# Expert dot products in the last stage: one row in sixteen moved from the vector engine to GpSimd and the scalar engine, with the scalar engine's one-hot loop unrolled

A Trainium2 kernel in raw Bass, reviewed for correctness before it was run.

## The reference

~~~python
import jax, jax.numpy as jnp
from jax import lax
import numpy as np
D_MODEL = 2048
BATCH = 1
SEQ = 256
DEPTH = 1
GRID_W = 64
MIX_WIDTH = D_MODEL
CONV_WIDTH = MIX_WIDTH // 2
NA_HEADS = 16
NA_HEAD_DIM = (MIX_WIDTH - CONV_WIDTH) // NA_HEADS
NA_WIDTH = NA_HEADS * NA_HEAD_DIM
CONV_KERNEL = 31
WIN_ROWS_MAX = 8
WIN_COLS = 16
D_FF = 4 * D_MODEL
IN_COLS = 2 * CONV_WIDTH + 3 * NA_WIDTH
RMS_EPS = 1e-6
LN_EPS = 1e-5
NEG_INF = -1e30
def rms_norm(x, g):
    xf = x.astype(jnp.float32)
    y = xf * lax.rsqrt(jnp.mean(xf * xf, axis=-1, keepdims=True) + RMS_EPS)
    return (y * g.astype(jnp.float32)).astype(x.dtype)
def layer_norm(x, g, b):
    xf = x.astype(jnp.float32)
    mu = jnp.mean(xf, axis=-1, keepdims=True)
    xc = xf - mu
    var = jnp.mean(xc * xc, axis=-1, keepdims=True)
    y = xc * lax.rsqrt(var + LN_EPS) * g.astype(jnp.float32) + b.astype(jnp.float32)
    return y.astype(x.dtype)
def conformer_conv_group(a, gate, w_dw, b_dw, ln_g, ln_b):
    u = a * jax.nn.sigmoid(gate)
    u = lax.conv_general_dilated(
        u, w_dw[:, None, :].astype(u.dtype),
        window_strides=(1,),
        padding=[(CONV_KERNEL // 2, CONV_KERNEL // 2)],
        dimension_numbers=("NWC", "WIO", "NWC"),
        feature_group_count=CONV_WIDTH,
    ) + b_dw.astype(u.dtype)
    return jax.nn.silu(layer_norm(u, ln_g, ln_b))
def neighbourhood_attention_group(q, k, v, rpb):
    B, T, _ = q.shape
    rows = T // GRID_W
    kr = min(WIN_ROWS_MAX, rows)
    r = np.arange(rows)
    c = np.arange(GRID_W)
    row_start = np.clip(r - kr // 2, 0, rows - kr)
    row_idx = row_start[:, None] + np.arange(kr)[None, :]
    col_start = np.clip(c - WIN_COLS // 2, 0, GRID_W - WIN_COLS)
    col_mask = (c[None, :] >= col_start[:, None]) & (c[None, :] < col_start[:, None] + WIN_COLS)
    dr = row_idx - r[:, None] + (WIN_ROWS_MAX - 1)
    dc = np.clip(c[None, :] - c[:, None], -(WIN_COLS - 1), WIN_COLS - 1) + (WIN_COLS - 1)
    bias = rpb[:, dr[:, None, :, None], dc[None, :, None, :]].astype(jnp.float32)
    def to_grid(t):
        return t.reshape(B, rows, GRID_W, NA_HEADS, NA_HEAD_DIM)
    qg, kg, vg = to_grid(q), to_grid(k), to_grid(v)
    k_rows = kg[:, row_idx]
    v_rows = vg[:, row_idx]
    s = jnp.einsum("brwhd,brkvhd->bhrwkv", qg, k_rows,
                   preferred_element_type=jnp.float32) * (NA_HEAD_DIM ** -0.5)
    s = jnp.where(col_mask[:, None, :], s + bias, NEG_INF)
    p = jax.nn.softmax(s.reshape(B, NA_HEADS, rows, GRID_W, kr * GRID_W), axis=-1)
    p = p.reshape(s.shape).astype(v.dtype)
    o = jnp.einsum("bhrwkv,brkvhd->brwhd", p, v_rows)
    return o.reshape(B, T, NA_WIDTH)
def first_inputs(seed: int = 0) -> dict:
    key = jax.random.key(seed)
    ks = jax.random.split(key, 16)
    f32 = jnp.float32
    x = jax.random.normal(ks[0], (BATCH, SEQ, D_MODEL), f32)
    w_in = jax.random.normal(ks[1], (DEPTH, D_MODEL, IN_COLS), f32) * D_MODEL ** -0.5
    w_dw = jax.random.normal(ks[2], (DEPTH, CONV_KERNEL, CONV_WIDTH), f32) * CONV_KERNEL ** -0.5
    b_dw = jax.random.normal(ks[3], (DEPTH, CONV_WIDTH), f32) * 0.01
    conv_ln_g = 1.0 + 0.05 * jax.random.normal(ks[4], (DEPTH, CONV_WIDTH), f32)
    conv_ln_b = 0.01 * jax.random.normal(ks[5], (DEPTH, CONV_WIDTH), f32)
    rpb = 0.02 * jax.random.normal(ks[6], (DEPTH, NA_HEADS, 2 * WIN_ROWS_MAX - 1, 2 * WIN_COLS - 1), f32)
    w_out = jax.random.normal(ks[7], (DEPTH, MIX_WIDTH, D_MODEL), f32) * MIX_WIDTH ** -0.5
    w_up = jax.random.normal(ks[8], (DEPTH, D_MODEL, D_FF), f32) * D_MODEL ** -0.5
    w_down = jax.random.normal(ks[9], (DEPTH, D_FF, D_MODEL), f32) * D_FF ** -0.5
    pre_mix_g = 1.0 + 0.05 * jax.random.normal(ks[10], (DEPTH, D_MODEL), f32)
    post_mix_g = 1.0 + 0.05 * jax.random.normal(ks[11], (DEPTH, D_MODEL), f32)
    pre_mlp_g = 1.0 + 0.05 * jax.random.normal(ks[12], (DEPTH, D_MODEL), f32)
    post_mlp_g = 1.0 + 0.05 * jax.random.normal(ks[13], (DEPTH, D_MODEL), f32)
    return {"x": x, "w_in": w_in, "w_dw": w_dw, "b_dw": b_dw, "conv_ln_g": conv_ln_g,
            "conv_ln_b": conv_ln_b, "rpb": rpb, "w_out": w_out, "w_up": w_up, "w_down": w_down,
            "pre_mix_g": pre_mix_g, "post_mix_g": post_mix_g, "pre_mlp_g": pre_mlp_g,
            "post_mlp_g": post_mlp_g}
def first_block(x, w_in, w_dw, b_dw, conv_ln_g, conv_ln_b, rpb, w_out, w_up, w_down,
              pre_mix_g, post_mix_g, pre_mlp_g, post_mlp_g):
    splits = [CONV_WIDTH, 2 * CONV_WIDTH, 2 * CONV_WIDTH + NA_WIDTH, 2 * CONV_WIDTH + 2 * NA_WIDTH]
    for l in range(DEPTH):
        h = rms_norm(x, pre_mix_g[l])
        proj = h @ w_in[l]
        a, gate, q, k, v = jnp.split(proj, splits, axis=-1)
        yc = conformer_conv_group(a, gate, w_dw[l], b_dw[l], conv_ln_g[l], conv_ln_b[l])
        ya = neighbourhood_attention_group(q, k, v, rpb[l])
        mix = jnp.concatenate([yc, ya], axis=-1) @ w_out[l]
        x = x + rms_norm(mix, post_mix_g[l])
        h = rms_norm(x, pre_mlp_g[l])
        f = jnp.square(jax.nn.relu(h @ w_up[l])) @ w_down[l]
        x = x + rms_norm(f, post_mlp_g[l])
    return x
MLA_HEADS = 16
Q_LORA = 512
KV_LORA = 512
QK_NOPE = 128
QK_ROPE = 64
V_HEAD = 128
QK_HEAD = QK_NOPE + QK_ROPE
ROPE_THETA = 10000.0
Q_BLOCK = 128
SGU_WIDTH = D_MODEL
SGU_GROUPS = 8
SGU_GROUP_DIM = SGU_WIDTH // SGU_GROUPS
CHUNK = 128
PEER_HEADS = 8
N_KEYS = 128
N_EXPERTS = N_KEYS * N_KEYS
PEER_TOPK = 16
KEY_DIM = 128
TOKEN_BLOCK = 128
EPS = 1e-6
OFF_CQ = Q_LORA
OFF_CKV = OFF_CQ + KV_LORA
OFF_KPE = OFF_CKV + QK_ROPE
OFF_SGU = OFF_KPE + 2 * SGU_WIDTH
IN_COLS_2 = OFF_SGU + 2 * D_MODEL
def rmsnorm(x, g):
    xf = x.astype(jnp.float32)
    r = lax.rsqrt(jnp.mean(xf * xf, axis=-1, keepdims=True) + EPS)
    return (xf * r).astype(x.dtype) * g
def layernorm(x, g, b):
    xf = x.astype(jnp.float32)
    mu = jnp.mean(xf, axis=-1, keepdims=True)
    var = jnp.mean(jnp.square(xf - mu), axis=-1, keepdims=True)
    return ((xf - mu) * lax.rsqrt(var + EPS)).astype(x.dtype) * g + b
def rope(x, positions):
    d = x.shape[-1]
    freqs = ROPE_THETA ** (-jnp.arange(0, d, 2, dtype=jnp.float32) / d)
    ang = positions.astype(jnp.float32)[..., None] * freqs
    cos = jnp.cos(ang)[:, :, None, :].astype(x.dtype)
    sin = jnp.sin(ang)[:, :, None, :].astype(x.dtype)
    x1, x2 = x[..., : d // 2], x[..., d // 2 :]
    return jnp.concatenate([x1 * cos - x2 * sin, x1 * sin + x2 * cos], axis=-1)
def causal_block_attention(q, k, v):
    B, S, H, Dq = q.shape
    Dv = v.shape[-1]
    nb = S // Q_BLOCK
    qb = q.reshape(B, nb, Q_BLOCK, H, Dq).transpose(1, 0, 2, 3, 4)
    key_pos = jnp.arange(S)
    scale = Dq ** -0.5
    def one_block(args):
        q_blk, blk = args
        s = jnp.einsum("bqhd,bkhd->bhqk", q_blk, k).astype(jnp.float32) * scale
        q_pos = blk * Q_BLOCK + jnp.arange(Q_BLOCK)
        mask = q_pos[:, None] >= key_pos[None, :]
        s = jnp.where(mask[None, None], s, -jnp.inf)
        p = jax.nn.softmax(s, axis=-1).astype(v.dtype)
        return jnp.einsum("bhqk,bkhd->bqhd", p, v)
    o = lax.map(one_block, (qb, jnp.arange(nb)))
    return o.transpose(1, 0, 2, 3, 4).reshape(B, S, H * Dv)
def mla_branch(c_q, c_kv, k_pe, positions, g_q_a, w_uq, g_kv_a, w_ukv):
    B, S, _ = c_q.shape
    q = jnp.einsum("bsr,rhd->bshd", rmsnorm(c_q, g_q_a), w_uq)
    q = jnp.concatenate([q[..., :QK_NOPE], rope(q[..., QK_NOPE:], positions)], axis=-1)
    kv = jnp.einsum("bsr,rhd->bshd", rmsnorm(c_kv, g_kv_a), w_ukv)
    k_nope, v = kv[..., :QK_NOPE], kv[..., QK_NOPE:]
    k_pe = rope(k_pe[:, :, None, :], positions)
    k = jnp.concatenate([k_nope, jnp.broadcast_to(k_pe, (B, S, MLA_HEADS, QK_ROPE))], axis=-1)
    return causal_block_attention(q, k, v)
def sgu_branch(z, ln_g, ln_b, w_spatial, b_spatial):
    z = jax.nn.gelu(z)
    u, v = z[..., :SGU_WIDTH], z[..., SGU_WIDTH:]
    v = layernorm(v, ln_g, ln_b)
    B, S, _ = v.shape
    vg = v.reshape(B, S // CHUNK, CHUNK, SGU_GROUPS, SGU_GROUP_DIM)
    w = w_spatial * jnp.tril(jnp.ones((CHUNK, CHUNK), dtype=w_spatial.dtype))[None]
    mixed = jnp.einsum("gts,bcsgd->bctgd", w, vg) + b_spatial.T[None, None, :, :, None]
    return u * mixed.reshape(B, S, SGU_WIDTH)
def peer_ffn(h, w_pq, peer_keys, peer_u, peer_v):
    B, S, D = h.shape
    q = jnp.einsum("bsd,dhk->bshk", h, w_pq).reshape(B, S, PEER_HEADS, 2, KEY_DIM)
    sub = jnp.einsum("bshpk,hpnk->bshpn", q, peer_keys).astype(jnp.float32)
    s, i = lax.top_k(sub, PEER_TOPK)
    cand = (s[..., 0, :, None] + s[..., 1, None, :]).reshape(B, S, PEER_HEADS, PEER_TOPK * PEER_TOPK)
    cidx = (i[..., 0, :, None] * N_KEYS + i[..., 1, None, :]).reshape(B, S, PEER_HEADS, PEER_TOPK * PEER_TOPK)
    top_s, pos = lax.top_k(cand, PEER_TOPK)
    idx = jnp.take_along_axis(cidx, pos, axis=-1)
    gate = jax.nn.softmax(top_s, axis=-1).astype(h.dtype)
    nt = (B * S) // TOKEN_BLOCK
    hb = h.reshape(nt, TOKEN_BLOCK, D)
    ib = idx.reshape(nt, TOKEN_BLOCK, PEER_HEADS, PEER_TOPK)
    gb = gate.reshape(nt, TOKEN_BLOCK, PEER_HEADS, PEER_TOPK)
    def one_block(args):
        x_blk, i_blk, g_blk = args
        u = jnp.take(peer_u, i_blk, axis=0)
        a = jax.nn.gelu(jnp.einsum("td,thkd->thk", x_blk, u)) * g_blk
        v = jnp.take(peer_v, i_blk, axis=0)
        return jnp.einsum("thk,thkd->td", a, v)
    return lax.map(one_block, (hb, ib, gb)).reshape(B, S, D)
def second_inputs(seed: int = 0) -> dict:
    key = jax.random.key(seed)
    ks = jax.random.split(key, 24)
    f32 = jnp.float32
    nrm = lambda k, shape, scale: jax.random.normal(k, shape, f32) * scale
    gain = lambda k, shape: 1.0 + 0.05 * jax.random.normal(k, shape, f32)
    L = DEPTH
    x = jax.random.normal(ks[0], (BATCH, SEQ, D_MODEL), f32)
    offsets = jax.random.randint(ks[1], (BATCH, 1), 0, 4096, dtype=jnp.int32)
    positions = offsets + jnp.arange(SEQ, dtype=jnp.int32)[None, :]
    return {
        "x": x,
        "positions": positions,
        "g_norm1": gain(ks[2], (L, D_MODEL)),
        "w_in": nrm(ks[3], (L, D_MODEL, IN_COLS_2), D_MODEL ** -0.5),
        "g_q_a": gain(ks[4], (L, Q_LORA)),
        "w_uq": nrm(ks[5], (L, Q_LORA, MLA_HEADS, QK_HEAD), Q_LORA ** -0.5),
        "g_kv_a": gain(ks[6], (L, KV_LORA)),
        "w_ukv": nrm(ks[7], (L, KV_LORA, MLA_HEADS, QK_NOPE + V_HEAD), KV_LORA ** -0.5),
        "sgu_ln_g": gain(ks[8], (L, SGU_WIDTH)),
        "sgu_ln_b": nrm(ks[9], (L, SGU_WIDTH), 0.02),
        "w_spatial": nrm(ks[10], (L, SGU_GROUPS, CHUNK, CHUNK), CHUNK ** -0.5),
        "b_spatial": gain(ks[11], (L, SGU_GROUPS, CHUNK)),
        "b_gate": nrm(ks[12], (L, 2 * D_MODEL), 0.01),
        "w_out": nrm(ks[13], (L, D_MODEL, D_MODEL), D_MODEL ** -0.5),
        "g_norm2": gain(ks[14], (L, D_MODEL)),
        "w_peer_q": nrm(ks[15], (L, D_MODEL, PEER_HEADS, 2 * KEY_DIM), D_MODEL ** -0.5),
        "peer_keys": nrm(ks[16], (L, PEER_HEADS, 2, N_KEYS, KEY_DIM), KEY_DIM ** -0.5),
        "peer_u": nrm(ks[17], (L, N_EXPERTS, D_MODEL), D_MODEL ** -0.5),
        "peer_v": nrm(ks[18], (L, N_EXPERTS, D_MODEL), PEER_HEADS ** -0.5),
        "g_final": gain(ks[19], (D_MODEL,)),
    }
def second_block(x, positions, g_norm1, w_in, g_q_a, w_uq, g_kv_a, w_ukv, sgu_ln_g, sgu_ln_b,
              w_spatial, b_spatial, b_gate, w_out, g_norm2, w_peer_q, peer_keys, peer_u,
              peer_v, g_final):
    for l in range(DEPTH):
        h = rmsnorm(x, g_norm1[l])
        proj = h @ w_in[l]
        c_q = proj[..., :OFF_CQ]
        c_kv = proj[..., OFF_CQ:OFF_CKV]
        k_pe = proj[..., OFF_CKV:OFF_KPE]
        z_sgu = proj[..., OFF_KPE:OFF_SGU]
        gates = jax.nn.sigmoid(proj[..., OFF_SGU:] + b_gate[l])
        o_a = mla_branch(c_q, c_kv, k_pe, positions, g_q_a[l], w_uq[l], g_kv_a[l], w_ukv[l])
        o_b = sgu_branch(z_sgu, sgu_ln_g[l], sgu_ln_b[l], w_spatial[l], b_spatial[l])
        merged = gates[..., :D_MODEL] * o_a + gates[..., D_MODEL:] * o_b
        x = x + merged @ w_out[l]
        h2 = rmsnorm(x, g_norm2[l])
        x = x + peer_ffn(h2, w_peer_q[l], peer_keys[l], peer_u[l], peer_v[l])
    return rmsnorm(x, g_final)
def setup_inputs(seed=0):
    out = dict(first_inputs(seed))
    for name, value in second_inputs(seed + 1).items():
        if name != "x":
            out[name + "_2"] = value
    return out
def reference(
    x, w_in, w_dw, b_dw, conv_ln_g, conv_ln_b, rpb, w_out, w_up, w_down, pre_mix_g, post_mix_g,
    pre_mlp_g, post_mlp_g, positions_2, g_norm1_2, w_in_2, g_q_a_2, w_uq_2, g_kv_a_2, w_ukv_2,
    sgu_ln_g_2, sgu_ln_b_2, w_spatial_2, b_spatial_2, b_gate_2, w_out_2, g_norm2_2, w_peer_q_2,
    peer_keys_2, peer_u_2, peer_v_2, g_final_2,
):
    x = first_block(
        x, w_in, w_dw, b_dw, conv_ln_g, conv_ln_b, rpb, w_out, w_up, w_down, pre_mix_g,
        post_mix_g, pre_mlp_g, post_mlp_g,
    )
    return second_block(
        x, positions_2, g_norm1_2, w_in_2, g_q_a_2, w_uq_2, g_kv_a_2, w_ukv_2, sgu_ln_g_2,
        sgu_ln_b_2, w_spatial_2, b_spatial_2, b_gate_2, w_out_2, g_norm2_2, w_peer_q_2,
        peer_keys_2, peer_u_2, peer_v_2, g_final_2,
    )
_drawn_inputs = setup_inputs
def setup_inputs(seed=0):
    import zlib
    import numpy as np
    out = dict(_drawn_inputs(seed))
    spreads = {}
    factors = {'b_dw': 3.148,
     'conv_ln_b': 4.581,
     'rpb': 6.706,
     'g_norm1_2': 2.685,
     'g_q_a_2': 8.0,
     'g_kv_a_2': 5.564,
     'sgu_ln_g_2': 5.312,
     'sgu_ln_b_2': 26.381,
     'b_spatial_2': 3.853,
     'b_gate_2': 22.818,
     'g_norm2_2': 8.0}
    for name, (base, spread) in spreads.items():
        noise = np.random.default_rng([zlib.crc32(name.encode()), seed]).standard_normal(out[name].shape)
        drawn = base * np.exp(spread * noise) if base else spread * noise
        out[name] = __import__('jax').numpy.asarray(drawn.astype(out[name].dtype))
    for name, factor in factors.items():
        out[name] = (out[name] * factor).astype(out[name].dtype)
    return out
~~~

## The kernel before

This version passed the check below.

Parts that the change does not touch are left out, as marked.

~~~python
from contextlib import ExitStack
import concourse.bass as bass
import numpy as np
from concourse import mybir
F32 = mybir.dt.float32
F32R = mybir.dt.float32r
I32 = mybir.dt.int32
U32 = mybir.dt.uint32
ACT = mybir.ActivationFunctionType
ALU = mybir.AluOpType
AX = mybir.AxisListType
P = 128
T = 256
NH = T // P
D = 2048
DC = D // P
CW = D // 2
CC = CW // P
TAPS = 31
PADT = T + TAPS - 1
HEADS, HD = 16, 64
GRID_W, WR, WC = 64, 8, 16
ROWS = T // GRID_W
FF = 4 * D
QUARTERS = FF // D
LORA, NOPE, ROPE, VH = 512, 128, 64, 128
QK = NOPE + ROPE
LC = LORA // P
GROUPS, GD = 8, 256
PH, NKEYS, TOPK = 8, 128, 16
PICKS = PH * TOPK
RING = 4
KPE_W = 256
GR = 8
NEG = -1e30
C_ID, C_NA, C_CAUSAL, C_TRIL, C_FREQ, C_IOTA = 0, 128, 384, 512, 640, 672
C_KEPT = 688
C_ALL = 800
VECS = [("pre_mix_g", DC), ("pre_mlp_g", DC), ("g_norm1_2", DC), ("g_norm2_2", DC), ("conv_ln_g", CC),
        ("conv_ln_b", CC), ("b_dw", CC), ("g_q_a_2", LC), ("g_kv_a_2", LC), ("b_spatial_2", GROUPS)]
VEC_AT = {}
# ... lines 42 to 45 left out
VEC_ROWS = _at
# ... lines 47 to 72 left out
class Core:
    def __init__(self, nc, ctx):
# ... lines 75 to 79 left out
        def sem(name):
            return ctx.enter_context(nc.semaphore(name))
# ... lines 82 to 92 left out
        self.ps = ctx.enter_context(nc.psum_tensor("ps", [P, 8, 512], F32))
# ... lines 94 to 111 left out
    def new(self, *names):
        self.stage += 1
        sems = [self.nc.alloc_semaphore(f"{n}_{self.stage}") for n in names]
        self.past += sems
        return sems
    def clear_semaphores(self):
# ... lines 118 to 126 left out
        for s in self.past:
            self.nc.release_semaphore(s)
# ... lines 129 to 326 left out
def first_norm_stage(core, gain_name, scratch):
    nc, x = core.nc, core.x
    NQ, W = 4, D // 4
    with ExitStack() as local:
# ... lines 331 to 339 left out
        def _(act):
            for q in range(NQ):
                act_part(act, 4 * q, 4 * q + 4)
                for half in range(NH):
                    n = NQ * half + q
                    nc.scalar.activation(squares[:, (n % 4) * W:(n % 4 + 1) * W], x[:, half, q * W:(q + 1) * W], ACT.Square,
                                         accum_out=parts[:, n:n + 1]).then_inc(x_sums, 1)
                    if half == 0:
                        act.wait_ge(x_sums, 2 * q + 1)
# ... lines 349 to 358 left out
        def _(pe):
            pe_part(pe)
def branch_stage(core, block, w, gain_row, gains, nexts, gained, junk):
    nc, base, outs = core.nc, core.tiles, core.outs
    split, core.ahead = core.ahead, 1
# ... lines 364 to 404 left out
    def _(dve):
        def scale(t):
            dve.wait_ge(core.slabs_used, (t + base) * RING + (RING + 2))
            nc.vector.tensor_tensor(gained[:, 0, cols(t)], bank(t, 0), gains[:, cols(t)], ALU.mult).then_inc(scaled, 1)
# ... lines 409 to 421 left out
    return core.outs_free, (3 + outs) * 2 + 6
def residual_tile_stage(core, block, gained, gained_when, eps, gain_name, junk, nexts=None, evacuate=None, next_w=512):
    nc, base, outs, x = core.nc, core.tiles, core.outs, core.x
    core.ahead = 1
# ... lines 426 to 473 left out
    def _(act):
        def high(q):
            for c in range(4 * q, 4 * q + 4):
                act.wait_ge(x_turned, c + 1)
                nc.scalar.activation(core.th[:, c, :], bank(c), ACT.Copy, scale=gain(c)).then_inc(x_high, 1)
        def squares(q):
            act.wait_ge(x_ready, 2 * q + 2)
            for half in range(NH):
                if q:
                    act.wait_ge(x_sums, 2 * q - 1 + half)
                nc.scalar.activation(junk[:, half, :], x[:, half, cols(q)], ACT.Square,
                                     accum_out=parts_x[:, 4 * half + q:4 * half + q + 1]).then_inc(x_sums, 1)
        act.wait_ge(mean_ready, 1)
        nc.scalar.activation(tmp, ms, ACT.Sqrt).then_inc(rooted, 1)
# ... lines 488 to 537 left out
    core.outs += 1
def setup_stage(core, ins, first, turned_taps):
    nc = core.nc
    with ExitStack() as local:
# ... lines 542 to 555 left out
        def _(pe):
            pe.wait_ge(const_in, 16)
            pe.wait_ge(rows_in, 16 * len(VECS))
            nc.tensor.transpose(core.ps[:, 0, 0:VEC_ROWS], rows[:], core.ident[0:VEC_ROWS, 0:VEC_ROWS]).then_inc(turned, 1)
            pe.wait_ge(taps_in, 16)
            for c in range(CC):
# ... lines 562 to 565 left out
        def _(act):
            for name, n in VECS:
                at = VEC_AT[name]
                src = ins[name][0]
                if len(src.shape) == 1:
                    src = src.rearrange("(c p) -> c p", p=P)
                act.dma_start(rows[at:at + n, :], src).then_inc(rows_in, 16)
            act.dma_start(taps[:], ins["w_dw"][0]).then_inc(taps_in, 16)
        @block.vector
# ... lines 575 to 582 left out
def gated_stage(core, glu, ut):
    nc = core.nc
    with ExitStack() as local:
# ... lines 586 to 601 left out
        @block.gpsimd
        def _(pool):
            nc.gpsimd.memset(ut[:, :, 0:side], 0.0).then_inc(pads, 1)
            nc.gpsimd.memset(ut[:, :, side + T:], 0.0).then_inc(pads, 1)
        @block.tensor
        def _(pe):
# ... lines 608 to 615 left out
def conv_norm_stage(core, conv, xc, sq, stat, scratch):
    nc = core.nc
    flat = "p c t -> p (c t)"
    with ExitStack() as local:
# ... lines 620 to 626 left out
        @block.gpsimd
        def _(pool):
            nc.gpsimd.memset(ones[:], 1.0 / CW).then_inc(ones_in, 1)
        @block.tensor
        def _(pe):
# ... lines 632 to 678 left out
def turn_stage(core, src, chunks, out_for):
    nc = core.nc
    with ExitStack() as local:
# ... lines 682 to 699 left out
        def _(dve):
            for c in range(1, chunks, 2):
                dve.wait_ge(turned, c + 1)
                nc.vector.tensor_copy(out_for(c), core.ps[:, 4 + c % 4, 0:T]).then_inc(odd_read, 1)
def attention_stage(core, heads, scale, spans, mask, products, v_of, vw, out, scratch, turn=None):
    nc = core.nc
    width = sum(n for _, n in spans)
    blocks = [(half, k) for half, (_, n) in enumerate(spans) for k in range(n // P)]
    with ExitStack() as local:
# ... lines 709 to 761 left out
        def _(act):
            for i in range(heads + lead):
# ... lines 764 to 770 left out
                if 0 <= h < heads:
# ... lines 772 to 774 left out
                    for half, (at, n) in enumerate(spans):
                        nc.scalar.activation(p[:, h % 2, at:at + n], s[:, h % 2, at:at + n], ACT.Exp,
                                             bias=peak[:, h % 2, half:half + 1],
                                             accum_out=total[:, h, half:half + 1]).then_inc(exps, 1)
        @block.vector
        def _(dve):
            for i in rounds:
# ... lines 782 to 811 left out
                if 0 <= h < heads:
                    dve.wait_ge(mixed, h + 1)
                    dve.wait_ge(summed, h + 1)
                    for half in range(NH):
                        nc.vector.tensor_scalar(out[:, half, h * vw:(h + 1) * vw],
                                                core.ps[:, 4 + h % 2, half * vw:(half + 1) * vw],
                                                inverse[:, h, half:half + 1], None, ALU.mult).then_inc(normed, 1)
def split_stage(core, src, chunks, hi, lo, scale=None):
    nc = core.nc
    with ExitStack() as local:
# ... lines 822 to 828 left out
def mlp_stage(core, block, w_up, w_down, gain_row, gains, total, gained, nexts, scratch, junk):
# ... lines 830 to 833 left out
    NT = D // 512
# ... lines 835 to 839 left out
    with ExitStack() as local:
# ... lines 841 to 862 left out
        def _(pe):
            def turn(q, n):
                pe.wait_ge(squared, q * (2 * NT) + 2 * n + 2)
                pe.wait_ge(f_low, q * (2 * NT) + 2 * n + 2)
                for half in range(NH):
# ... lines 868 to 870 left out
                    last.then_inc(turned, 1)
            def quarter(q, first):
                for n in range(first, 2 * NT):
                    tile = q * (2 * NT) + (base + n)
# ... lines 875 to 886 left out
        def _(act):
            def read_out(q, n):
                tile = q * (2 * NT) + (base + n)
                act.wait_ge(core.slabs_used, tile * RING + (RING + 2))
                for half in range(NH):
                    nc.scalar.activation(relu[:, n % 2, half, :], core.ps[:, 2 * (n % 2) + half, :],
                                         ACT.Relu, scale=core.factor[:, half:half + 1]).then_inc(core.outs_free, 1)
            def high(q, n):
                for half in range(NH):
# ... lines 896 to 898 left out
            def square(n):
                act.wait_ge(core.outs_free, (LAST * (2 * NT) + outs + NT + n) * 2 + 6)
                for half in range(NH):
                    if n:
                        act.wait_ge(summed, 2 * n - 1 + half)
                    nc.scalar.activation(junk[:, half, :], total[:, half, n * 512:(n + 1) * 512], ACT.Square,
                                         accum_out=parts[:, 4 * half + n:4 * half + n + 1]).then_inc(summed, 1)
            def quarter(q, done, last=False):
                for n in range(2 * NT):
# ... lines 908 to 923 left out
        @block.gpsimd
        def _(pool):
            nc.gpsimd.memset(total[:], 0.0).then_inc(cleared, 1)
            with pool.Fori(0, QUARTERS) as q:
                for n in range(NT):
                    pool.wait_ge(core.outs_free, (q * (2 * NT) + (outs + n)) * 2 + 6)
                    for half in range(NH):
                        r = relu[:, n % 2, half, :]
                        nc.gpsimd.tensor_tensor(square[:, n % 2, half, :], r, r, ALU.mult).then_inc(squared, 1)
        @block.vector
        def _(dve):
# ... lines 935 to 941 left out
            def low(q, n):
                for half in range(NH):
                    dve.wait_ge(f_high, q * (2 * NT) + 2 * n + half + 1)
                    o = (slice(None), slice(4 * n, 4 * n + 4), slice(half * P, (half + 1) * P))
                    nc.vector.tensor_tensor(fl[o], core.ps[:, 4 + half, :].rearrange("p (j t) -> p j t", j=4),
                                            fh[o].bitcast(F32), ALU.subtract).then_inc(f_low, 1)
            def scale(n):
                dve.wait_ge(core.outs_free, (LAST * (2 * NT) + outs + NT + n) * 2 + 6)
                for half in range(NH):
# ... lines 951 to 989 left out
def rotate(nc, step, x1, x2, cos, sin, t1, t2):
# ... lines 991 to 996 left out
    step(tt(x2, x2, t1, ALU.add))
def latent_hooks(core, lat, ch, cl, kr, cos, sin, positions, junk, few):
    nc = core.nc
    two_pi = 6.283185307179586
# ... lines 1001 to 1023 left out
    def by_scalar(act, slab):
        if slab < 2:
            act.wait_ge(core.outs_free, outs * 2 + 4)
            for j in (2 * slab, 2 * slab + 1):
                nc.scalar.activation(squares[:, j, :], latent(j), ACT.Square, accum_out=ms[:, j:j + 1]).then_inc(sums, 1)
        if slab == 2:
            act.wait_ge(mean_ready, 1)
            nc.scalar.activation(tmp, ms, ACT.Sqrt).then_inc(rooted, 1)
        if 7 <= slab < 11:
            for c in (2 * slab - 14, 2 * slab - 13):
                act.wait_ge(turned, c + 1)
                nc.scalar.activation(ch[:, c, :], bank(c), ACT.Copy, scale=core.v("g_q_a_2", c)).then_inc(high, 1)
        if slab == 11:
            act.wait_ge(angles, 1)
# ... lines 1038 to 1099 left out
UQ_W = 384
# ... lines 1101 to 1151 left out
def sgu_hooks(core, u, v, w, g_rows, b_rows, w_in, g_in, b_in, scratch):
# ... lines 1153 to 1180 left out
    def by_scalar(act, slab):
        if slab == 0:
            act.wait_ge(core.outs_free, outs * 2 + 4)
            nc.scalar.activation(junk[:], v[:, 0, :], ACT.Identity, accum_out=mean[:, 0:1]).then_inc(sums, 1)
        if slab in (2, 3):
            act.wait_ge(sums, slab - 1)
            act.wait_ge(centred, slab - 1)
            nc.scalar.activation(junk[:], v[:, slab - 2, :], ACT.Square, accum_out=ms[:, slab - 2:slab - 1]).then_inc(sums, 1)
        if slab == 4:
            act.wait_ge(mean_ready, 1)
# ... lines 1191 to 1242 left out
def gates_and_heads_stage(core, source, b_gate, q, kv, kr, cos, sin, masks, ob, nexts, scratch, few):
# ... lines 1244 to 1251 left out
    with ExitStack() as local:
# ... lines 1253 to 1333 left out
        def _(act):
            def step(k):
# ... lines 1336 to 1342 left out
                if 0 <= h < HEADS:
                    act.wait_ge(peaked, h + 1)
                    for half, (at, m) in enumerate(spans):
                        nc.scalar.activation(s[:, at:at + m], s[:, at:at + m], ACT.Exp, bias=peak[:, half:half + 1],
                                             accum_out=total[:, h, half:half + 1]).then_inc(exps, 1)
                h = k - 3
                if 0 <= h < HEADS:
                    act.wait_ge(inverted, h + 1)
                    act.wait_ge(qr_copied, min(k + 1, HEADS))
                    for half in range(NH):
                        nc.scalar.activation(key(h, half), core.ps[:, 7, half * VH:(half + 1) * VH], ACT.Copy,
                                             scale=inverse[:, h, half:half + 1]).then_inc(normed, 1)
            def open_gates(t):
                act.wait_ge(core.outs_free, (t + outs) * 2 + 6)
# ... lines 1357 to 1365 left out
        @block.gpsimd
        def _(pool):
            nc.gpsimd.memset(masks[:, P:2 * P], 0.0).then_inc(masks_made, 1)
            for b in (0, 2):
                nc.gpsimd.tensor_copy(masks[:, b * P:(b + 1) * P], core.const[:, C_CAUSAL:C_CAUSAL + P]).then_inc(masks_made, 1)
        @block.vector
        def _(dve):
# ... lines 1373 to 1458 left out
def experts_of_pairs(core, dve, step, u, sub, b):
# ... lines 1460 to 1467 left out
    step.all(v.scalar_tensor_tensor(out=b.expert_f[:], in0=b.keys_of[:, 0, where], scalar=float(NKEYS),
                                    in1=b.keys_of[:, 1, where], op0=ALU.mult, op1=ALU.add))
    v.tensor_copy(b.index[:, where], b.expert_f[:]).then_inc(b.picked, 1)
class Named:
    pass
PICK_PARTS = (best_keys, best_pairs, experts_of_pairs)
EARLY_UNITS = 4
PICK_DOTS = 232
def gather_row(nc, p, n, peer_u):
    nc.gpsimd.indirect_dma_start(
        p.rows[:, n % GR, :], None, peer_u, bass.IndirectOffsetOnAxis(ap=p.index[:, n:n + 1], axis=0)
    ).then_inc(p.landed[n % GR], 16)
def out_and_queries_stage(core, block, w_out, w_queries, gain_rows, keys_in_dram, x_home, peer_u, p):
    nc, base, outs = core.nc, core.tiles, core.outs
# ... lines 1482 to 1488 left out
    with ExitStack() as local:
# ... lines 1490 to 1575 left out
        def _(act):
            def high(q):
                for c in range(4 * q, 4 * q + 4):
                    act.wait_ge(x_turned, c + 1)
                    nc.scalar.activation(p.th[:, c, :], bank(c), ACT.Copy, scale=gain(c)).then_inc(x_high, 1)
            def squares(q):
                act.wait_ge(core.outs_free, (q + outs) * 2 + 6)
                for half in range(NH):
                    n = NH * q + half
                    nc.scalar.activation(p.squares[:, n % 2, :], x[:, half, cols(q)], ACT.Square,
                                         accum_out=parts[:, 4 * half + q:4 * half + q + 1]).then_inc(x_sums, 1)
                    if n:
                        act.wait_ge(x_sums, n)
# ... lines 1589 to 1600 left out
            def copy_scores(t):
                act.wait_ge(factored, 6)
                for half in range(NH):
                    act.wait_ge(scored, 2 * t + half + 1)
                    nc.scalar.activation(p.sub[:, half, 4 * t:4 * t + 4, :],
                                         core.ps[:, 4 + half, :].rearrange("p (j n) -> p j n", j=4), ACT.Copy,
                                         scale=core.factor[:, half:half + 1]).then_inc(scores_out, 1)
            for s in range(8 * RING):
                if s >= split:
# ... lines 1610 to 1627 left out
        @block.gpsimd
        def _(pool):
            pool.wait_ge(core.slabs_used, (base + 8) * RING + 2)
            pool.wait_ge(p.picked, 1)
            for n in range(GR):
                gather_row(nc, p, n, peer_u)
# ... lines 1634 to 1657 left out
                if s in (5, 9, 13, 17):
                    add((s - 5) // 4)
                if s in (7, 11, 15):
                    low((s - 7) // 4)
                if s == 18:
                    low(3)
                if s == 19:
                    dve.wait_ge(x_sums, 2 * 4)
                    step(nc.vector.tensor_reduce(ms, parts.rearrange("p (h q) -> p h q", h=NH), AX.X, ALU.add))
                    nc.vector.tensor_scalar(ms, ms, 1.0 / D, 1e-6, ALU.mult, ALU.add).then_inc(mean_ready, 1)
                if s == 20:
                    dve.wait_ge(rooted, 1)
                    newton_root(nc, step, ms, core.factor, tmp)
                if s in (21, 22):
                    norm_h2(s - 21)
                if s >= 23:
                    pick((s - 23) // 3, (s - 23) % 3)
            for part in range(3):
                pick(3, part)
    core.tiles += 8
    core.outs += 8
def peer_stage(core, block, p, peer_u, peer_v, counts, gain, out):
    nc = core.nc
    UNITS, KB, SLOTS, HALF = NH * PH, 1024, 6, D // 2
    v_rows = peer_v.rearrange("(a b) d -> a b d", a=NKEYS)
    v_pieces = peer_v.rearrange("e (c n) -> (e c) n", c=2)
    with ExitStack() as local:
        core.local = local
        (done, freed, shifted, exped, gelued, weighted, turned, columns, rows_hot, rows_one, hot_used, distant, read,
         iota_in, sums_in, x_back, gain_in, added, sums, mean_ready, rooted, normed, stored, final, piece_used,
         pieces_indexed, slab_used) = core.new(
            "dve_done", "rows_used", "shifted", "exponentiated", "gelued", "weighted", "picks_turned",
            "columns_copied", "rows_hot", "rows_one", "hot_used", "distant", "spread_read", "iota_in",
            "sums_in", "x_back", "gain_in", "x_added", "x_sums", "mean_ready", "rooted", "normed",
            "stored", "final_steps", "pieces_used", "pieces_indexed", "expert_slabs_used")
        cols_hot = core.new("cols_hot_low", "cols_hot_high")
        slab_in = core.new(*[f"expert_slab_in{i}" for i in range(SLOTS)])
        piece_landed = core.new(*[f"piece_landed{i}" for i in range(GR)])
        landed, rows = p.landed, p.rows
        place = core.place
        by_expert = place("by_expert", [P, NH, NKEYS, P], at=-48 * KB)
        junk = place("junk", [P, 2, D], at=16 * KB)
        row_hot = place("row_hot", [P, 8, NKEYS], at=80 * KB)
        col_hot = place("col_hot", [P, 8, NKEYS], at=84 * KB)
        turned_keys = place("turned_keys", [P, 2, P], at=90 * KB)
        turned_w = place("turned_weight", [P, P], at=91 * KB)[:]
        slabs = place("expert_slabs", [P, SLOTS, HALF], at=-112 * KB)
        summed = place("x_and_pieces", [P, NH, HALF], at=-88 * KB)
        pieces = place("expert_pieces", [P, GR, HALF], at=-80 * KB)
        piece_at = (core.const[:, C_TRIL:C_TRIL + PICKS].bitcast(U32), place("piece_index", [P, PICKS], U32, at=92 * KB)[:])
        piece_f = (core.const[:, C_TRIL:C_TRIL + PICKS], place("piece_number", [P, PICKS], at=92 * KB)[:])
        gains = place("g_final_rows", [P, D], at=-32 * KB)
        result = place("result", [P, NH, D], at=-24 * KB)
        iota = core.const[:, C_NA:C_NA + NKEYS]
        weight = core.const[:, C_NA + NKEYS:C_NA + NKEYS + NH * PICKS]
        left = place("x_left", [P, NH, HALF], at=-48 * KB)
        ms, rf, tmp, sums_of = core.small[:, 0:2], core.small[:, 2:4], core.small[:, 4:6], core.small[:, 16:24]
        rows_out = out.rearrange("(h p) d -> p h d", p=P)
        both_sides = (left, summed)
# ... lines 1717 to 1719 left out
        def _(sp):
            sp.dma_start(iota, counts).then_inc(iota_in, 16)
            for m in range(SLOTS):
                sp.wait_ge(freed, NH * PICKS + m // 2 + 1)
                sp.dma_start(slabs[:, m], v_rows[:, m, 0:HALF]).then_inc(slab_in[m], 16)
            sp.wait_ge(freed, NH * PICKS + 4)
            sp.wait_ge(p.x_kept, 16)
            sp.dma_start(summed[:], rows_out[:, :, HALF:D]).then_inc(sums_in, 16)
            for m in range(SLOTS, NKEYS):
                sp.wait_ge(slab_used, m - SLOTS + 1)
                sp.dma_start(slabs[:, m % SLOTS], v_rows[:, m, 0:HALF]).then_inc(slab_in[m % SLOTS], 16)
                if m == NKEYS // 2:
                    sp.dma_start(left[:], rows_out[:, :, 0:HALF]).then_inc(x_back, 16)
                    sp.dma_start(gains[:], gain.partition_broadcast(P)).then_inc(gain_in, 16)
            for half in range(NH):
                for part in range(2):
                    at = slice(part * D // 2, (part + 1) * D // 2)
                    sp.wait_ge(normed, 2 * half + part + 1)
                    sp.dma_start(rows_out[:, half, at], result[:, half, at]).then_inc(stored, 16)
            sp.wait_ge(stored, 16 * 2 * NH)
        @block.gpsimd
        def _(pool):
            for n in range(GR, UNITS * TOPK):
                if n % TOPK == 0:
                    pool.wait_ge(p.picked, n // TOPK + 1)
                pool.wait_ge(freed, n + 1)
                gather_row(nc, p, n, peer_u)
            pool.wait_ge(freed, NH * PICKS + GR)
            pool.wait_ge(pieces_indexed, NH)
            for n in range(UNITS * TOPK):
                if n >= GR:
                    pool.wait_ge(piece_used, n - GR + 1)
                nc.gpsimd.indirect_dma_start(
                    pieces[:, n % GR, :], None, v_pieces,
                    bass.IndirectOffsetOnAxis(ap=piece_at[n % NH][:, n // NH:n // NH + 1], axis=0)
                ).then_inc(piece_landed[n % GR], 16)
        @block.vector
        def _(dve):
            step, final_step = Steps(dve, done), Steps(dve, final)
            wide = p.total[:].unsqueeze(2).broadcast_to([P, PH, TOPK])
            def tops(half):
                return p.top[:, half * PH:(half + 1) * PH, :]
            def shift(half):
                step(nc.vector.tensor_copy(p.total[:], tops(half)[:, :, 0:1].rearrange("p g k -> p (g k)")))
                nc.vector.tensor_tensor(tops(half), tops(half), wide, ALU.subtract).then_inc(shifted, 1)
            def share(half):
                dve.wait_ge(exped, half + 1)
                step(nc.vector.tensor_reduce(p.total[:], tops(half), AX.X, ALU.add))
                step(nc.vector.reciprocal(p.total[:], p.total[:]))
                step(nc.vector.tensor_tensor(tops(half), tops(half), wide, ALU.mult))
            def weigh(half):
                dve.wait_ge(gelued, half + 1)
# ... lines 1772 to 1774 left out
                dve.wait_ge(hot_used, P + at + 4)
                for n in range(at, at + 4):
                    nc.vector.tensor_scalar(row_hot[:, n % 8, :], iota, turned_keys[:, 0, n:n + 1],
                                            turned_w[:, n:n + 1], ALU.is_equal, ALU.mult).then_inc(rows_hot, 1)
            def cols_by_vector(at):
                dve.wait_ge(hot_used, P + at + 4)
                nc.vector.tensor_tensor(col_hot[:, at % 8:at % 8 + 4, :], iota.unsqueeze(1).broadcast_to([P, 4, NKEYS]),
                                        turned_keys[:, 1, at:at + 4].unsqueeze(2).broadcast_to([P, 4, NKEYS]),
                                        ALU.is_equal).then_inc(cols_hot[at % 8 // 4], 4)
            def index_pieces():
                step.all(*[nc.vector.scalar_tensor_tensor(out=piece_f[half], in0=p.keys_of[:, 0, half_of(half)], scalar=float(NKEYS),
                                                          in1=p.keys_of[:, 1, half_of(half)], op0=ALU.mult, op1=ALU.add)
                           for half in range(NH)])
                for half in range(NH):
                    nc.vector.tensor_scalar(piece_at[half], piece_f[half], 2.0, 1.0, ALU.mult, ALU.add).then_inc(
                        pieces_indexed, 1)
            nc.vector.memset(core.small[:, 60:61], 0.0).then_inc(freed, GR)
            nc.vector.memset(core.small[:, 61:62], 0.0).then_inc(hot_used, 8)
            nc.vector.memset(core.small[:, 62:63], 0.0).then_inc(read, 2)
            dve.wait_ge(p.scores_out, 2 * 4)
            parts_left = 3 * (UNITS - EARLY_UNITS)
            for u in range(UNITS):
                for j in range(TOPK):
                    n = u * TOPK + j
                    dve.wait_ge(landed[n % GR], n // GR * 16 + 16)
                    if n:
                        dve.wait_ge(freed, n + GR - 1)
                    nc.vector.tensor_tensor_reduce(out=junk[:, n % 2, :], in0=rows[:, n % GR, :], in1=p.h2[:, u // PH, :],
                                                   scale=1.0, scalar=0.0, op0=ALU.mult, op1=ALU.add,
                                                   accum_out=weight[:, n:n + 1]).then_inc(freed, 1)
                    k = n * parts_left // PICK_DOTS
                    if k < (n + 1) * parts_left // PICK_DOTS and k < parts_left:
                        PICK_PARTS[k % 3](core, dve, step, EARLY_UNITS + k // 3, p.sub, p)
                    if n in (4 * TOPK + 6, PICK_DOTS + 1):
                        shift(u // PH)
                    if n in (5 * TOPK + 6, 15 * TOPK + 6):
                        share(u // PH)
                    if j == 2 and u == PH:
                        weigh(0)
                    if n == PICK_DOTS + 4:
                        index_pieces()
            weigh(1)
            dve.wait_ge(iota_in, 16)
            dve.wait_ge(columns, 4)
            def add_piece(n):
                dve.wait_ge(piece_landed[n % GR], n // GR * 16 + 16)
                if n >= NH:
                    dve.wait_ge(piece_used, n - NH + 1)
                half, c = n % NH, n % NH * PICKS + n // NH
                nc.vector.scalar_tensor_tensor(out=summed[:, half, :], in0=pieces[:, n % GR, :], scalar=weight[:, c:c + 1],
                                               in1=summed[:, half, :], op0=ALU.mult, op1=ALU.add).then_inc(piece_used, 1)
            for r in range(P // 8):
                rows_by_vector(8 * r)
                cols_by_vector(8 * r + 4)
# ... lines 1829 to 1835 left out
            for half in range(NH):
                dve.wait_ge(slab_used, NKEYS + half)
                for q in range(2):
                    c = slice(q * 512, (q + 1) * 512)
# ... lines 1840 to 1854 left out
        def _(pe):
            mm = nc.tensor.matmul
            def turn(half):
                pe.wait_ge(p.picked, (half + 1) * PH)
                if half:
                    pe.wait_ge(columns, 2)
# ... lines 1861 to 1863 left out
                pe.wait_ge(weighted, half + 1)
                nc.tensor.transpose(core.ps[:, 6, 2 * P:3 * P], weight[:, half_of(half)], core.ident).then_inc(turned, 1)
            def spread(g, half, i):
                n = half * P + i
# ... lines 1868 to 1873 left out
            def slab(m):
                pe.wait_ge(slab_in[m % SLOTS], m // SLOTS * 16 + 16)
                for half in range(NH):
# ... lines 1877 to 1879 left out
                    if half == NH - 1 or m == NKEYS - 1:
                        end.then_inc(slab_used, 1)
            turn(0)
            with pe.Fori(0, P // 8) as g:
# ... lines 1884 to 1888 left out
                    spread(r, 1, i)
            pe.wait_ge(read, 2 + 2 * P // 4)
            for m in range(NKEYS):
                slab(m)
        @block.scalar
        def _(act):
            def hot_by_scalar(count, half, t, at, which):
                act.wait_ge(hot_used, t + (half * P + at + 4))
                for w in which:
                    for i in range(4):
                        n = at + i
                        nc.scalar.activation((row_hot, col_hot)[w][:, n % 8, :], iota, ACT.Abs, scale=-1.0,
                                             bias=turned_keys[:, w, bass.ds(t + n, 1)]).then_inc(distant, 1)
                act.wait_ge(distant, count)
                for w in which:
                    hot = (row_hot, col_hot)[w][:, at % 8:at % 8 + 4, :]
                    nc.scalar.activation(hot, hot, ACT.Relu, scale=-1.0, bias=1.0).then_inc(
                        (rows_one, cols_hot[at % 8 // 4])[w], 4)
                if 0 in which:
                    act.wait_ge(rows_one, t + (half * P + at + 4))
                    for i in range(4):
                        n = at + i
                        nc.scalar.activation(row_hot[:, n % 8, :], row_hot[:, n % 8, :], ACT.Copy,
                                             scale=turned_w[:, bass.ds(t + n, 1)]).then_inc(rows_hot, 1)
            def read_out(g, half, bank):
                act.wait_ge(hot_used, g * 8 + (half * P + bank * 4 + 12))
                nc.scalar.copy(by_expert[:, half, :, bass.ds(g * 8 + bank * 4, 4)],
                               core.ps[:, 4 + bank, :].rearrange("p (t k) -> p k t", t=4)).then_inc(read, 1)
            def exponentiate(half):
                act.wait_ge(shifted, half + 1)
                mine = p.top[:, half * PH:(half + 1) * PH, :]
                nc.scalar.activation(mine, mine, ACT.Exp).then_inc(exped, 1)
            def gelu(half):
                act.wait_ge(freed, (half + 1) * PICKS + GR)
                mine = weight[:, half_of(half)]
                nc.scalar.activation(mine, mine, ACT.Gelu_apprx_tanh).then_inc(gelued, 1)
            def copy_keys(half):
                act.wait_ge(turned, 2 * half + 1)
                nc.scalar.copy(turned_keys[:], core.ps[:, 6, 0:2 * P].rearrange("p (s t) -> p s t", s=2)).then_inc(columns, 1)
            def copy_weight(half):
                act.wait_ge(turned, 2 * half + 2)
                nc.scalar.copy(turned_w, core.ps[:, 6, 2 * P:3 * P]).then_inc(columns, 1)
            exponentiate(0)
            copy_keys(0)
            gelu(0)
            copy_weight(0)
            act.wait_ge(p.x_kept, 16)
            act.wait_ge(iota_in, 16)
            act.wait_ge(columns, 2)
            both = (0, 1)
            for k in range(2):
                hot_by_scalar(8 * (k + 1), 0, 0, 4 * k, both)
            with act.Fori(0, P // 8 - 1) as g:
                for bank in range(2):
                    read_out(g, 0, bank)
                    hot_by_scalar(g * 16 + 8 * (bank + 3), 0, g * 8, 8 + 4 * bank, both)
            for bank in range(2):
                read_out(P // 8 - 1, 0, bank)
            exponentiate(1)
            copy_keys(1)
            act.wait_ge(columns, 3)
            nc.scalar.activation(core.small[:, 60:61], turned_keys[:, 0, 0:1], ACT.Gelu_apprx_tanh).then_inc(distant, 1)
            count = 2 * P + 1
            hot_by_scalar(count + 4, 1, 0, 0, (1,))
            gelu(1)
            copy_weight(1)
            act.wait_ge(freed, NH * PICKS + GR)
            for r in range(P // 8):
                read_out(r, 1, 0)
                if r + 1 < P // 8:
                    hot_by_scalar(count + 4 * (r + 2), 1, 8 * r, 8, (1,))
                read_out(r, 1, 1)
            nc.scalar.activation(core.small[:, 60:61], core.ident[:, 0:1], ACT.Sqrt).then_inc(distant, 1)
            act.wait_ge(slab_used, 80)
            for half in range(NH):
                act.wait_ge(piece_used, NH * PICKS - NH + half + 1)
                nc.scalar.activation(result[:, half, HALF:D], summed[:, half, :], ACT.Square,
                                     accum_out=sums_of[:, 4 * half + 2:4 * half + 3]).then_inc(sums, 1)
            for n in range(2 * NH):
                half, q = n // 2, n % 2
                c = slice(q * 512, (q + 1) * 512)
                act.wait_ge(added, n + 1)
                nc.scalar.activation(result[:, half, c], left[:, half, c], ACT.Square,
                                     accum_out=sums_of[:, 4 * half + q:4 * half + q + 1]).then_inc(sums, 1)
            for half in range(NH):
                act.wait_ge(mean_ready, half + 1)
                nc.scalar.activation(tmp[:, half:half + 1], ms[:, half:half + 1], ACT.Sqrt).then_inc(rooted, 1)
def build(nc, ins, out):
    with ExitStack() as ctx:
        core = Core(nc, ctx)
        KB = 1024
# ... lines 1980 to 1991 left out
        def copy_to(dst):
            def evacuate(act, t, half, psum):
                return nc.scalar.copy(dst[:, half, bass.ds(t * 512, psum.shape[-1])], psum)
            return evacuate
        def scale_to(dst, func=ACT.Copy):
            def evacuate(act, t, half, psum):
                return nc.scalar.activation(dst[:, half, bass.ds(t * 512, psum.shape[-1])], psum, func,
                                            scale=core.factor[:, half:half + 1])
            return evacuate
        *biases_in, masked_biases = core.new("upper_biases_in", "lower_biases_in", "biases_masked")
        def mask_biases(pool):
            window = core.const[:, C_NA:C_NA + T].unsqueeze(1).broadcast_to([P, 2, T])
            for half in range(NH):
                pool.wait_ge(biases_in[half], 16 * ROWS * NH)
                for h in range(0, HEADS, 2):
                    pool.wait_ge(core.slabs_used, (6 + 4 * half + h // 4) + 3)
                    nc.gpsimd.tensor_tensor(bias[:, h:h + 2, half, :], bias[:, h:h + 2, half, :], window,
                                            ALU.add).then_inc(masked_biases, 1)
            pool.wait_ge(masked_biases, HEADS)
        def load_some(sp, n0, n):
            for k in range(n0, n0 + n):
# ... lines 2013 to 2021 left out
        with ExitStack() as local:
            core.local = local
            taps, = core.new("taps_done")
            SLABS = 6 * RING
# ... lines 2026 to 2143 left out
_INS = ["x", "w_in", "w_dw", "b_dw", "conv_ln_g", "conv_ln_b", "rpb", "w_out", "w_up", "w_down", "pre_mix_g",
# ... lines 2145 to 2147 left out
def kernel(**inputs):
# ... lines 2149 to 2154 left out
    for name in _INS:
# ... lines 2156 to 2160 left out
        ins[name] = nc.dram_tensor(f"in_{name}", a.shape, _mybir.dt.from_np(a.dtype), kind="ExternalInput").ap()
    arrays["shape_constants"] = shape_constants()
    ins["shape_constants"] = nc.dram_tensor("shape_constants", (P, C_ALL), F32, kind="ExternalInput").ap()
    for name in ("peer_u_2", "peer_v_2"):
        assert ins[name].shape[0] == 1
    out = nc.dram_tensor("out", (1, T, D), F32, kind="ExternalOutput").ap()
# ... lines 2167 to 2170 left out
~~~

## The change

The vector engine computes all 256 gathered-row dot products of the expert stage and is the busy engine there. This version hands every sixteenth row to two other engines: GpSimd multiplies the gathered row in place by the normalised activations, and the scalar engine sums the products into the row's `weight` column. The vector engine skips those rows and frees their ring slots with a double increment on the following row. The scalar engine's one-hot loop becomes a Python loop so that the sums can be interleaved with it.

~~~diff
--- before.py
+++ after.py
@@ -1678,19 +1678,21 @@
     core.outs += 8
 def peer_stage(core, block, p, peer_u, peer_v, counts, gain, out):
     nc = core.nc
     UNITS, KB, SLOTS, HALF = NH * PH, 1024, 6, D // 2
+    POOLED = range(10, NH * PH * TOPK, 16)
     v_rows = peer_v.rearrange("(a b) d -> a b d", a=NKEYS)
     v_pieces = peer_v.rearrange("e (c n) -> (e c) n", c=2)
     with ExitStack() as local:
         core.local = local
         (done, freed, shifted, exped, gelued, weighted, turned, columns, rows_hot, rows_one, hot_used, distant, read,
          iota_in, sums_in, x_back, gain_in, added, sums, mean_ready, rooted, normed, stored, final, piece_used,
-         pieces_indexed, slab_used) = core.new(
+         pieces_indexed, slab_used, multiplied, summed_up) = core.new(
             "dve_done", "rows_used", "shifted", "exponentiated", "gelued", "weighted", "picks_turned",
             "columns_copied", "rows_hot", "rows_one", "hot_used", "distant", "spread_read", "iota_in",
             "sums_in", "x_back", "gain_in", "x_added", "x_sums", "mean_ready", "rooted", "normed",
-            "stored", "final_steps", "pieces_used", "pieces_indexed", "expert_slabs_used")
+            "stored", "final_steps", "pieces_used", "pieces_indexed", "expert_slabs_used",
+            "rows_multiplied", "products_summed")
         cols_hot = core.new("cols_hot_low", "cols_hot_high")
         slab_in = core.new(*[f"expert_slab_in{i}" for i in range(SLOTS)])
         piece_landed = core.new(*[f"piece_landed{i}" for i in range(GR)])
         landed, rows = p.landed, p.rows
@@ -1743,8 +1745,13 @@
                 if n % TOPK == 0:
                     pool.wait_ge(p.picked, n // TOPK + 1)
                 pool.wait_ge(freed, n + 1)
                 gather_row(nc, p, n, peer_u)
+                m = n - 2
+                if m in POOLED:
+                    pool.wait_ge(landed[m % GR], m // GR * 16 + 16)
+                    row = rows[:, m % GR, :]
+                    nc.gpsimd.tensor_tensor(row, row, p.h2[:, m // PICKS, :], ALU.mult).then_inc(multiplied, 1)
             pool.wait_ge(freed, NH * PICKS + GR)
             pool.wait_ge(pieces_indexed, NH)
             for n in range(UNITS * TOPK):
                 if n >= GR:
@@ -1795,14 +1802,17 @@
             parts_left = 3 * (UNITS - EARLY_UNITS)
             for u in range(UNITS):
                 for j in range(TOPK):
                     n = u * TOPK + j
-                    dve.wait_ge(landed[n % GR], n // GR * 16 + 16)
-                    if n:
-                        dve.wait_ge(freed, n + GR - 1)
-                    nc.vector.tensor_tensor_reduce(out=junk[:, n % 2, :], in0=rows[:, n % GR, :], in1=p.h2[:, u // PH, :],
-                                                   scale=1.0, scalar=0.0, op0=ALU.mult, op1=ALU.add,
-                                                   accum_out=weight[:, n:n + 1]).then_inc(freed, 1)
+                    if n not in POOLED:
+                        dve.wait_ge(landed[n % GR], n // GR * 16 + 16)
+                        if n:
+                            dve.wait_ge(freed, n + GR - 1 - (n - 2 in POOLED))
+                        if n - 1 in POOLED:
+                            dve.wait_ge(summed_up, POOLED.index(n - 1) + 1)
+                        nc.vector.tensor_tensor_reduce(out=junk[:, n % 2, :], in0=rows[:, n % GR, :], in1=p.h2[:, u // PH, :],
+                                                       scale=1.0, scalar=0.0, op0=ALU.mult, op1=ALU.add,
+                                                       accum_out=weight[:, n:n + 1]).then_inc(freed, 1 + (n - 1 in POOLED))
                     k = n * parts_left // PICK_DOTS
                     if k < (n + 1) * parts_left // PICK_DOTS and k < parts_left:
                         PICK_PARTS[k % 3](core, dve, step, EARLY_UNITS + k // 3, p.sub, p)
                     if n in (4 * TOPK + 6, PICK_DOTS + 1):
@@ -1909,8 +1919,14 @@
                     for i in range(4):
                         n = at + i
                         nc.scalar.activation(row_hot[:, n % 8, :], row_hot[:, n % 8, :], ACT.Copy,
                                              scale=turned_w[:, bass.ds(t + n, 1)]).then_inc(rows_hot, 1)
+            def sum_products(first, end):
+                for j in range(first, end):
+                    n = POOLED[j]
+                    act.wait_ge(multiplied, j + 1)
+                    row = rows[:, n % GR, :]
+                    nc.scalar.activation(row, row, ACT.Copy, accum_out=weight[:, n:n + 1]).then_inc(summed_up, 1)
             def read_out(g, half, bank):
                 act.wait_ge(hot_used, g * 8 + (half * P + bank * 4 + 12))
                 nc.scalar.copy(by_expert[:, half, :, bass.ds(g * 8 + bank * 4, 4)],
                                core.ps[:, 4 + bank, :].rearrange("p (t k) -> p k t", t=4)).then_inc(read, 1)
@@ -1927,9 +1943,11 @@
                 nc.scalar.copy(turned_keys[:], core.ps[:, 6, 0:2 * P].rearrange("p (s t) -> p s t", s=2)).then_inc(columns, 1)
             def copy_weight(half):
                 act.wait_ge(turned, 2 * half + 2)
                 nc.scalar.copy(turned_w, core.ps[:, 6, 2 * P:3 * P]).then_inc(columns, 1)
+            sum_products(0, 4)
             exponentiate(0)
+            sum_products(4, 8)
             copy_keys(0)
             gelu(0)
             copy_weight(0)
             act.wait_ge(p.x_kept, 16)
@@ -1937,14 +1955,17 @@
             act.wait_ge(columns, 2)
             both = (0, 1)
             for k in range(2):
                 hot_by_scalar(8 * (k + 1), 0, 0, 4 * k, both)
-            with act.Fori(0, P // 8 - 1) as g:
+            for g in range(P // 8 - 1):
                 for bank in range(2):
                     read_out(g, 0, bank)
                     hot_by_scalar(g * 16 + 8 * (bank + 3), 0, g * 8, 8 + 4 * bank, both)
+                if g % 2 == 1:
+                    sum_products(8 + g // 2, 9 + g // 2)
             for bank in range(2):
                 read_out(P // 8 - 1, 0, bank)
+            sum_products(15, 16)
             exponentiate(1)
             copy_keys(1)
             act.wait_ge(columns, 3)
             nc.scalar.activation(core.small[:, 60:61], turned_keys[:, 0, 0:1], ACT.Gelu_apprx_tanh).then_inc(distant, 1)
~~~

## The check

The check is the build for the chip, then a run in the instruction-level simulator with its race detector on. The run must end, and the outputs must be finite and agree with the reference within bounds. The ways it can end:

A. it passes
B. a data race: two accesses to the same memory (SBUF, PSUM or DRAM) that nothing orders, a PSUM bank conflict among them
C. a semaphore race: a wait that different increments can meet, or an increment or clear that is not ordered with a wait and can change what the wait sees
D. deadlock or hang: instructions wait on each other for ever, whether the build finds the cycle, the simulator stops, or the run times out
E. NaN or inf turns up in an output or on the way
F. wrong values: finite, but they differ from the reference by more than the check allows
G. a read of memory that was never written or still holds another tile's data, or an access out of bounds
H. the build refuses the kernel: no space, an operand or instruction that the hardware rules do not allow, or a check of the builder such as low-precision accumulation
I. the chip stops the program with an error

## The review, before the run

`POOLED` is 10, 26, …, 250: sixteen rows, eight per half, all in ring slot 2. The code outside the shown parts is taken to behave as it did in the passing version.

**`freed` counts.** The memset gives 8.
- After dot m-1, with m pooled, `freed` is m+8. Dot m+1 adds 2 and makes it m+10, the old value at that point.
- Dot m+1 waits for m+8, so dot m-1 is done and `junk[(m+1)%2]` is free.
- Dot m+2 waits for m+8 through `- (n - 2 in POOLED)`. Its junk half was last used by dot m-2, so this is safe.
- Dot m+3 waits for m+10, so dot m+1 is done.
- The total after dot 255 is 264, which `gelu(1)`, the piece gathers and the half-1 `read_out` expect. `gelu(0)` needs 136, reached at dot 127.
- Only the vector engine increments `freed`, so no foreign increment can satisfy a wait.

**Slot 2 of `rows`.**
- The chain is gather m, `landed[2]`, GpSimd multiply, `multiplied`, scalar sum, `summed_up`, dot m+1, `freed`, gather m+8.
- Gather m+8 waits for m+9, which only dot m+1's double increment can meet.
- For m=10 the landed wait is 1*16+16 = 32, the second gather into that slot. For m=250 it is 512.
- The slabs laid over slot 2 (m=4,5) wait for `freed` 259. The value jumps from 258 to 260 at dot 251, after the last sum. The x reload waits for 260, which is dot 251 itself.

**`h2` on GpSimd.** This is a new reader. The multiply of row 10 follows gather 12, which waited for `freed` 13, so dot 4 had already read `h2` behind the same write. The half index `m // PICKS` equals `u // PH`. Later overwriters wait for 264, which is downstream of the last multiply.

**`weight` columns.** The scalar engine writes columns that the vector engine skips. `gelu` reads its own engine's accumulator outputs, and the order runs through `summed_up`, dots 123 or 251, and `freed`. `weigh(0)` touches columns 0–127 only, while the next pooled column is 138.

**Deadlock.** This place deserves the least trust, because the scalar engine's program order now gates the vector engine.
- `exponentiate(0)` stands between sums 3 and 4. It needs `shift(0)` at n=70, and row 74's sum is first needed by dot 75. `share(0)` at n=86 comes after it.
- Sums 4 to 7 precede `copy_keys(0)` and `gelu(0)`. None of them needs anything past dot 116: row 122's multiply follows gather 124, which needs `freed` 125.
- `weigh(0)` at n=130 needs `gelu(0)`, which needs dot 127.
- Sums 8 to 14 run after g = 1, 3, …, 13. The one-hot work of half 0 depends on the tensor engine, not on later dots.
- The tightest case is `sum_products(15, 16)` ahead of `exponentiate(1)`. `share(1)` at n=246 waits for that exponential. Row 250's multiply follows gather 252, which needs `freed` 253, reached at dot 244. The unit-15 pick needed at gather 240 finishes at n=231, and `shift(1)` runs at 233. The cycle does not close, by two dots.

**Unrolled loop.** `bass.ds` with integer starts is already used by the half-1 calls. The `distant` counts run 8, 16, then g*16+24 and +32, ending at 256 as `count = 2 * P + 1` assumes. The new sums do not touch `distant`.

**Operands and names.** In-place GpSimd `tensor_tensor` and in-place scalar activation with `accum_out` both occur elsewhere in the kernel. `ACT.Copy` with `accum_out` is not visible elsewhere (another sum uses `Identity`), so a builder objection is a small residual risk. The names and variables of `core.new` match at 29 each. Two more semaphores should fit, but the live total is not visible.

**Numerics.** The products and sums stay in fp32, and only the summation route changes.

Chances: A 88, B 3, C 1, D 3, E 0.5, F 1, G 0.5, H 2.5, I 0.5.

Forecast: A

## The result

The version passed the check. It also gave the right result on a Trainium2 chip.

## Which parts matter

Each of these was run through the same check:

- the change without its part at lines 1747 to 1747 (from `pool.wait_ge(freed, NH * PICKS + GR)`) of the kernel before: deadlocked ("DeadlockException: Deadlock detected! / simulate(): machine quiescent with 24 timeline(s) still parked — deadlock: /   core 0 I-14495: parked on SemWait { wait: SyncWait { sync_type: semaphore, id: 116, ant_name: Some("rows_used_22"), wait_mode: sem_ge_imm, wait_value: Some(257), wait_reg: None }, receive_overhead_ns: 0 }")

## Why

The run with a part left out removes the insertion just before `pool.wait_ge(freed, NH * PICKS + GR)`, that is, the GpSimd multiply and its `.then_inc(multiplied, 1)`.
- The scalar engine's first work in its block is `sum_products(0, 4)`, which waits for `multiplied` 1. Nothing raises it any more.
- On the vector engine, dots 0 to 9 run, row 10 is skipped, and dot 11 stops at `dve.wait_ge(summed_up, POOLED.index(n - 1) + 1)`.
- `freed` rests at 8 + 10 = 18, and everything that needs more parks.
- The wait named in the report, `rows_used_22` at 257, matches the first slab load on SP (`NH * PICKS + m // 2 + 1`, m = 0). It is a victim of the stall, not its source.

That run shows that the stage does not finish without the hand-over; that the vector engine stops at dot m+1, m being a pooled row, is read from the code. It does not test the counts, which rest on the code and on the pass.

**Ring slot.** The order is gather m, `landed`, multiply, `multiplied`, sum, `summed_up`, dot m+1, `freed`, gather m+8. Gather m+8 needs m+9. Before dot m+1, `freed` is at most m+8, and its `1 + (n - 1 in POOLED)` makes it m+10. So the slot cannot be refilled while GpSimd or the scalar engine uses it. Without the `summed_up` wait, dot m+1 could release a row still being summed, which would be a race (not run).

**Double increment.** Adding only 1 would hang the stage at dot 27. By then 25 dots have run, `freed` is 33, and dot 27 waits for 34 (not run). With the 2, the total after dot 255 is 264, as `gelu(1)` and the piece gathers expect.

**`- (n - 2 in POOLED)`.** By the counts this term is for overlap only. Without it, dot m+2 would wait for m+9, which dot m+1 reaches anyway (not run). With it, the wait is m+8, and the dot that last used that `junk` half, m-2, is already done.

**`weight` columns.** The scalar engine writes the columns that the vector engine skips. `gelu(half)` follows the half's sums through `summed_up`, dot 123 or 251, and `freed`, so the same-engine read of accumulator output is ordered.

**Scalar program order.** The narrowest place is `sum_products(15, 16)`.
- In scalar code it stands before `exponentiate(1)`.
- In vector code dot 244 stands before dot 246, and `share(1)` follows dot 246 and waits for that exponential.
- In GpSimd code the multiply of row 250 follows gather 252, which needs `freed` 253.
- Dot 244 brings `freed` to 253, so GpSimd, then the scalar engine, then `share(1)` can go on.

With `m = n - 5` the multiply would follow gather 255, which needs 256. Only dot 247 reaches that, and it stands after `share(1)`. The three engines would then wait in a ring (not run).

**The unrolled loop.** `sum_products` indexes `POOLED[j]` in Python and uses constant wait values, so `g` must be a Python number. The `distant` counts still end at 14 * 16 + 32 = 256.

The evidence does not settle whether the change is faster, which of the waits could be dropped, or how much room the left-out lines leave in semaphores.

## On a chip

The version also gave the right result on a Trainium2 chip, so correctness there rests on that run. Open is the speed: the Trainium skill's SBUF page says that a VectorE instruction with two SBUF inputs and a GpSimd instruction that reads SBUF exclude each other for a whole instruction, and the pooled multiplies can run beside such dots. No timing is shown.

## The review in hindsight

The forecast of A was right. The step that decided it was following the scalar engine's program order into the vector engine's waits: "The cycle does not close, by two dots." The numbers hold: gather 252 needs `freed` 253, dot 244 gives it, and `share(1)` follows dot 246. The `freed` table also holds line by line, and the left-out run is consistent with dot m+1 hanging on the GpSimd multiply.

One argument was thinner than it reads. For `h2`, "dot 4 had already read `h2`" names a dot that itself reads only the first half. Row 138 reads the second half, and there the same kind of step holds: its multiply follows gather 140, which needs `freed` 141, reached at dot 132. "Later overwriters wait for 264" is also stated without a line, and the printed code does not place `p.h2`. A tighter statement is that the last half-0 multiply, row 122, precedes dot 123 and so `gelu(0)`, and the last half-1 multiply, row 250, precedes dot 251. Neither gap changed the outcome.

## What to carry to other kernels

When work from one engine's counted loop moves to another engine, list the counter's value after each iteration and check every wait on it, including loads that use the total. Here a skipped row was paid for by a double increment placed behind a wait for the engine that took the row over. Then write down the new engine's program order and look for a wait in the old engine that depends on its own later work; the left-out run shows that one missing producer parks even distant loads, so the wait named in a report may be only a victim.
